# Two-layer modulated convolution and pooling network with product-key expert retrieval

A Trainium2 kernel in raw Bass, and a series of changes to it. Each change is traced through the code, then its result is given.

The kernel runs two layers over 256 tokens in raw engine programs: a gated convolution in layer 0, windowed pooling in layer 1, each followed by product-key expert retrieval, with modulated norms before them and a final norm at the end. SP streams weight tiles through a ring of four; ScalarE rounds each into `high`, VectorE writes the remainder into `low`, and for the projections TensorE multiplies into two alternating `ps` banks. GpSimd adds the gates into a DRAM table and fetches them back, and PSUM buffer `gp` holds the norm sums, the modulation sums and the scattered gates. Counting semaphores order everything: `product`, seeded with 4, frees ring slots, `high_ready` and `low_ready` announce tiles, `evac_dve` and `evac_act`, seeded with 2, free the banks, and `msum_done` and `mod_taken` pass the modulation sums.

## The inputs

The reference program's inputs, by name, type and shape:

~~~text
x: float32 [1, 256, 1024]
c: float32 [1, 1024]
norm1_g: float32 [2, 1024]
norm2_g: float32 [2, 1024]
w_mod: float32 [2, 1024, 6144]
b_mod: float32 [2, 6144]
conv_w_in: float32 [1, 1024, 3072]
conv_w: float32 [1, 3, 1024]
conv_w_out: float32 [1, 1024, 1024]
pool_w_in: float32 [1, 1024, 1024]
pool_w_grp: float32 [1, 4, 256, 256]
pool_scale: float32 [1, 1024]
pool_w_out: float32 [1, 1024, 1024]
peer_w_q: float32 [2, 1024, 2048]
peer_k1: float32 [2, 128, 128]
peer_k2: float32 [2, 128, 128]
peer_u: float32 [2, 16384, 1024]
peer_v: float32 [2, 16384, 1024]
final_g: float32 [1024]
~~~

## The kernel

This version passes the check below. Parts that the changes do not touch are left out, as marked.

~~~python
from contextlib import ExitStack
import concourse.bass as bass
from concourse import mybir
F32 = mybir.dt.float32
F32R = mybir.dt.float32r
BF16 = mybir.dt.bfloat16
U32 = mybir.dt.uint32
ALU = mybir.AluOpType
ACT = mybir.ActivationFunctionType
AX_X = mybir.AxisListType.X
P = 128
D = 1024
DC = D // P
T = 256
TC = T // P
LAYERS = 2
NEXT = 5
MODS = 6
HEADS = 8
KEYS = 128
TOPK = 16
HALF = KEYS // 2
EPS = 1e-6
RING = 4
AHEAD = 3
WINDOWS = (16, 8, 4, 2)
PAD = max(WINDOWS)
TAPS = 3
SET = 8
SETS = P // SET
PAIRS = SET // 2
TURN = 76
FIRST_SET = 80
BANKS = 4
FOLDS = BANKS + KEYS - FIRST_SET
PARTS = 3
CHUNK = 1024
CHUNKS = KEYS * P // CHUNK
WRING = 4
WTILES = 2
GROUPS = KEYS // WTILES
LOWEST = -3.0e38
C_C, C_N1, C_N2 = 0, 8, 24
C_BM = 40
C_CW = C_BM + LAYERS * MODS * DC
C_PS = C_CW + TAPS * DC
C_FG = C_PS + DC
C_IOTA = C_FG + DC
C_EYE = C_IOTA + P
C_CNT = C_EYE + P
SMALL = C_CNT + len(WINDOWS) * PAD
HEAD = [(1, 0, 1), (1, 1, 1), (1, 2, 2), (1, 4, 2), (1, 6, 2), (0, 0, 2), (0, 2, 2), (0, 4, 2), (0, 6, 1), (0, 7, 1)]
STREAM = [[("conv_in", 24), ("conv_out", 8), ("query", 16), ("up", KEYS), ("down", KEYS)],
# ... lines 54 to 62 left out
    def __init__(self, eng, sem):
        self.eng, self.sem, self.n = eng, sem, 0
# ... lines 65 to 68 left out
    def need(self, value):
        self.eng.wait_ge(self.sem, value)
    def link(self, ins):
        self.need(self.did(ins))
def program(nc, small, x_in, k_t, w_mod, conv_in, conv_out, query, up, down, pool_in, pool_group, pool_out,
            x_spill, out):
    AT, TILES = places()
# ... lines 76 to 80 left out
    with ExitStack() as ctx:
        def sb(name, shape, dt):
            return ctx.enter_context(nc.sbuf_tensor(name, shape, dt))
        def sem(name):
            return ctx.enter_context(nc.semaphore(name))
        A = sb("acts", [P, KEYS * T], F32)
# ... lines 87 to 107 left out
        table = [nc.dram_tensor(f"table{n}", (P * KEYS * P, 1), F32, kind="Internal").ap() for n in range(LAYERS)]
# ... lines 109 to 114 left out
        def part(a, n):
            return A[:, a:a + n]
        X = part(0, DC * T).rearrange("p (c t) -> p c t", c=DC)
# ... lines 118 to 120 left out
        keys = part(15360, 2 * P).rearrange("p (s n) -> p s n", s=2)
        B0 = HALF * T
        mhead = part(B0, 2 * DC * D).rearrange("p (m k n) -> p m k n", m=2, k=DC)
        xr = part(13312, DC * T).rearrange("p (c t) -> p c t", c=DC)
        SQ0 = 11264
        sq = part(SQ0, DC * T).rearrange("p (c t) -> p c t", c=DC)
        total = part(10240 + 3 * T, T)
        sd = part(10240, T)
        vp = part(B0, 2 * (T + 2)).rearrange("p (s t) -> p s t", s=2)
        cs = part(B0 + 1024, 2 * T).rearrange("p (s t) -> p s t", s=2)
        cv = part(B0 + 1536, 3 * T).rearrange("p (s t) -> p s t", s=3)
        Z = part(B0 + 2560, DC * T).rearrange("p (c t) -> p c t", c=DC)
        UP = part(B0 + 4864, DC * (PAD + T)).rearrange("p (c t) -> p c t", c=DC)
        W1 = part(B0 + 7168, 2 * (PAD + T)).rearrange("p (c t) -> p c t", c=2)
        W2 = part(B0 + 7936, 2 * (PAD + T)).rearrange("p (c t) -> p c t", c=2)
        WS = part(B0 + 8704, 2 * PAD).rearrange("p (c t) -> p c t", c=2)
        ROWS = TC * HEADS
        E = part(B0, TC * D).rearrange("p (tc n) -> p tc n", tc=TC)
        B1 = TURN * T
        Q = part(B1, 2 * HEADS * T).rearrange("p (n t) -> p n t", n=2 * HEADS)
        S = part(B1 + 4096, ROWS * 2 * KEYS)
        EQ = part(B1 + 8192, 2 * 2 * TOPK * TOPK)
        o = B1 + 9216
        SC = part(o, T)
        FL = part(o + 256, T).bitcast(U32)
        IDX = part(o + 512, 2 * T).bitcast(U32)
        AB = part(o + 1024, 4 * TOPK).bitcast(U32)
        EX = part(o + 1088, 2 * T)
        GT1 = part(o + 1600, P)
        PLACE = part(o + 1600 + P, TOPK)
        SUM = part(o + 1856, ROWS)
        RS = part(o + 1872, ROWS)
# ... lines 153 to 159 left out
        def psum(name, n):
            return ctx.enter_context(nc.psum_tensor(name, [P, n, 512], F32))
# ... lines 162 to 184 left out
        msum_done = sem("msum_done")
        mod_taken = sem("mod_taken")
        const_ready = sem("const_ready")
        cexp = sem("cexp")
        x_ready = sem("x_ready")
        warmed = sem("warmed")
        sq_done, stat_done, sd_done = sem("sq_done"), sem("stat_done"), sem("sd_done")
        xr_done, mh_done, ml_done = sem("xr_done"), sem("mh_done"), sem("ml_done")
        z_ready, freed = sem("z_ready"), sem("freed")
        score_done, score_out = sem("score_done"), sem("score_out")
        soft_in, soft_exp = sem("soft_in"), sem("soft_exp")
        picked, landed, weighed = sem("picked"), sem("landed"), sem("weighed")
        zeroed = [sem(f"zeroed{n}") for n in range(LAYERS)]
# ... lines 198 to 202 left out
        spilled, reloaded = sem("spilled"), sem("reloaded")
        acc_done = sem("acc_done")
        acc_out_act = sem("acc_out_act")
        acc_out_dve = sem("acc_out_dve")
        back = sem("back")
        step = sem("step")
        total_done, half_done = sem("total_done"), sem("half_done")
        stored = sem("stored")
        def tile_row(s):
            return raw[:, s]
        def flat(t):
            return t[:].rearrange("p a b -> p (a b)")
        def side(m):
            return acc[:, m % 4] if m % 4 < 2 else ps[:, m % 4 - 2]
        def turned_back(c):
            b = (ps, acc)[c // 4]
            return b[:, c % 4 // 2, (c % 2) * T:(c % 2 + 1) * T]
        block = ctx.enter_context(nc.Block())
        @block.sync
        def _(sp):
            sp.sem_inc(mtile_used, 2)
            sp.sem_inc(next_used, NEXT)
            sp.dma_start(sm[:], small).then_inc(small_in, 16)
            def load(layer, name, j, s):
                n0 = AT[layer, name]
# ... lines 228 to 231 left out
                src = src[j] if static else src[bass.ds(j, 1)].rearrange("a p n -> (a p) n")
                sp.dma_start(tile_row(s), src).then_inc(raw_full[s], 16)
            def load_mod(layer, m, k, t, slot):
                sp.wait_ge(mtile_used, t + 1)
                sp.dma_start(mtile[:, slot], w_mod[layer, k * P:(k + 1) * P, m * D:(m + 1) * D]
# ... lines 237 to 263 left out
            def run(layer, name, tiles, first=0):
                with sp.Fori(0, tiles // RING) as i:
                    for s in range(RING):
                        load(layer, name, i * RING + (first + s), s)
# ... lines 268 to 310 left out
                    def next_mod(i, q):
                        sp.wait_ge(next_used, i * NEXT + (q + 1))
                        w = w_mod[1, :, q * D:(q + 1) * D].rearrange("(k p) n -> k p n", p=P)
                        sp.dma_start(ntile[:, q], w[bass.ds(i, 1)].rearrange("a p n -> (a p) n")
                                     ).then_inc(next_in[q], 16)
# ... lines 316 to 321 left out
                    with sp.Fori(0, DC - 1) as i:
                        for q in range(8):
                            load(0, "down", i * 8 + (HALF + 8 + q), q % RING)
                            if q < NEXT:
                                next_mod(i + 1, q)
            for n in range(4):
                sp.wait_ge(xr_done, 4 * DC + 2 * n + 2)
                sp.dma_start(out[:, 2 * n * T:(2 * n + 2) * T],
                             A[:, B0 + 2 * n * T:B0 + (2 * n + 2) * T]).then_inc(stored, 16)
            sp.wait_ge(stored, 4 * 16)
        @block.gpsimd
        def _(pool):
            nc.gpsimd.memset(ones[:], 1.0).then_inc(const_ready, 1)
            nc.gpsimd.memset(eps[:], EPS).then_inc(const_ready, 1)
            nc.gpsimd.memset(zeros[:], 0.0).then_inc(const_ready, 1)
            nc.gpsimd.memset(macc[:, 2:MODS].rearrange("p m n -> p (m n)"), 0.0).then_inc(const_ready, 1)
            nc.gpsimd.memset(nothing, 0.0).then_inc(const_ready, 1)
            def add_gates(layer, p):
                pool.wait_ge(picked, layer * HEADS + p + 1)
                if layer or p:
                    pool.wait_ge(landed, 16 * TOPK * (layer * HEADS + p))
                for k in range(TOPK):
                    col = p * TOPK + k
                    nc.gpsimd.indirect_dma_start(
                        table[layer], bass.IndirectOffsetOnAxis(ap=DEST[:, col:col + 1], axis=0),
                        GT0[:, col:col + 1], None,
                        compute_op=ALU.add).then_inc(landed, 16)
            def fetch(layer, i, s, free):
                if free is not None:
                    pool.wait_ge(weighed, free)
                n = WTILES * P
                at = i * (WRING * n) + s * n
                cols = bass.ds(at, n) if not isinstance(at, int) else slice(at, at + n)
                nc.gpsimd.dma_start(wt[s], rows[layer][:, cols]).then_inc(wt_in[s], 16)
            for layer in range(LAYERS):
                pool.wait_ge(zeroed[layer], 16 * CHUNKS)
                for p in range(HEADS):
                    add_gates(layer, p)
                pool.wait_ge(landed, 16 * TOPK * HEADS * (layer + 1))
                for s in range(WRING):
                    if s == 1:
                        pool.wait_ge(product, AT[layer, "down"] + RING)
                    fetch(layer, 0, s, layer * GROUPS - WRING + s + 1 if layer else None)
                with pool.Fori(0, GROUPS // WRING - 1) as i:
                    for s in range(WRING):
                        fetch(layer, i + 1, s, i * WRING + (layer * GROUPS + s + 1))
        @block.scalar
        def _(act):
            act.sem_inc(evac_act, 2)
            act.sem_inc(evac_dve, 2)
            def round_tile(n, s):
                act.wait_ge(product, n + 1)
                nc.scalar.activation(flat(high[s]), tile_row(s), ACT.Copy).then_inc(high_ready, 1)
            def arrived(k, s):
                act.wait_ge(raw_full[s], k * 16)
            def ahead(i, n0, s):
                t = s + AHEAD
                arrived(i + (n0 // RING + t // RING + 1), t % RING)
                round_tile(i * RING + (n0 + t), t % RING)
            def second_half(i, n, bank_, to):
                act.wait_ge(product, i * RING + (n + 1 + RING))
                nc.scalar.activation(to, bank_[:, T:2 * T], ACT.Copy).then_inc(half_out, 1)
            def load_table(func):
                warm_count[0] += 1
                nc.scalar.activation(warm[:], eps[:], func).then_inc(warmed, 1)
                act.wait_ge(warmed, warm_count[0])
            warm_count = [0]
            def square(c):
                nc.scalar.activation(sq[:, c], X[:, c], ACT.Square).then_inc(sq_done, 1)
            def norm(k):
                if k == 0:
                    act.wait_ge(x_in_s, 16)
                    for c in range(DC):
                        square(c)
                elif k % 2:
                    act.dma_start(x_spill, flat2(X)).then_inc(spilled, 16)
                act.wait_ge(stat_done, k + 1)
                nc.scalar.activation(sd, gp[:, 0, T:2 * T], ACT.Sqrt, bias=eps[:, 0:1],
                                     scale=1.0 / D).then_inc(sd_done, 1)
                if k == 4:
                    return
                if k == 0:
                    for n in range(AHEAD):
                        arrived(1, n)
                        nc.scalar.activation(flat(high[n]), tile_row(n), ACT.Copy).then_inc(high_ready, 1)
                shift = mod[:, (3 * (k % 2)) * DC:(3 * (k % 2) + 1) * DC]
                act.wait_ge(mod_taken, (2, 5, 7, 8)[k])
                for c in range(DC):
                    act.wait_ge(xr_done, DC * k + c + 1)
                    nc.scalar.activation(mov_h[:, c], xr[:, c], ACT.Identity,
                                         bias=shift[:, c:c + 1]).then_inc(mh_done, 1)
            def flat2(v):
                return v.rearrange("p c t -> p (c t)")
            def split_z(free, ready):
                for c in range(DC):
                    act.wait_ge(*free(c))
                    act.wait_ge(*ready(c))
                    nc.scalar.activation(mov_h[:, c], Z[:, c], ACT.Copy).then_inc(mh_done, 1)
            def only_round(n0, tiles):
                with act.Fori(0, tiles // RING) as i:
                    for s in range(RING):
                        ahead(i, n0, s)
            def round_and_square(n0, evac0):
                for c in range(DC + 1):
                    if c < DC:
                        ahead(c // RING, n0, c % RING)
                    if c:
                        act.wait_ge(evac_dve, 2 + evac0 + c)
                        nc.scalar.activation(sq[:, c - 1], X[:, c - 1], ACT.Square).then_inc(sq_done, 1)
            act.dma_start(keys, k_t[0]).then_inc(keys_in, 16)
            act.wait_ge(small_in, 16)
            nc.scalar.activation(ctmp[:], sm[:, C_C:C_C + DC], ACT.Exp, scale=-1.0).then_inc(cexp, 1)
            act.wait_ge(const_ready, 2)
            load_table(ACT.Sqrt)
            for layer in range(LAYERS):
                norm_k = 2 * layer
                norm(norm_k)
                if layer == 0:
                    only_round(AT[0, "conv_in"], 24)
                    split_z(lambda c: (freed, c + 1), lambda c: (evac_dve, 2 + 3 * (c + 1)))
                    round_and_square(AT[0, "conv_out"], 24)
                else:
                    n0 = AT[1, "pool_in"]
                    for j in range(8):
                        ahead(j // RING, n0, j % RING)
                        act.wait_ge(product, n0 + j + 1 + RING)
                        nc.scalar.activation(UP[:, j, PAD:PAD + T], ps[:, j % 2, 0:T], ACT.Copy).then_inc(evac_dve, 1)
                    split_z(lambda c: (product, AT[1, "pool_group"] + RING), lambda c: (z_ready, c + 1))
                    n0 = AT[1, "pool_group"]
                    for j in range(4):
                        ahead(0, n0, j)
                        act.wait_ge(product, n0 + j + 1 + RING)
                        for c in range(2 * j, 2 * j + 2):
                            nc.scalar.activation(mov_h[:, c], ps[:, j % 2, (c % 2) * T:(c % 2 + 1) * T], ACT.Copy,
                                                 scale=sm[:, C_PS + c:C_PS + c + 1]).then_inc(mh_done, 1)
                    round_and_square(AT[1, "pool_out"], 44)
                norm(norm_k + 1)
                n0 = AT[layer, "query"]
                load_table(ACT.Gelu)
                for s in range(RING):
                    ahead(0, n0, s)
                    if s < 2:
                        act.wait_ge(product, n0 + s + 1 + RING)
                        nc.scalar.activation(A[:, B1 + s * T:B1 + (s + 1) * T], ps[:, s, 0:T], ACT.Copy
                                             ).then_inc(evac_act, 1)
# ... lines 467 to 503 left out
                def place(i, s):
                    return A[:, bass.ds(i * (RING * T) + (FIRST_SET + s) * T, T)]
# ... lines 506 to 579 left out
        def _(dve):
            steps = Steps(dve, step)
            did, need, link = steps.did, steps.need, steps.link
            def turn(v, n):
                return v.rearrange("p (r n) -> p r n", n=n)
            def rest_of(n):
                if n < TILES:
                    dve.wait_ge(high_ready, n + 1)
                    nc.vector.tensor_tensor(flat(low[n % RING]), tile_row(n % RING),
                                            flat(high[n % RING]).bitcast(F32), ALU.subtract).then_inc(low_ready, 1)
            def slot(n):
                rest_of(n + AHEAD)
# ... lines 592 to 604 left out
            def head_mod(m):
                for n, (block_, k0, ks) in enumerate(HEAD):
                    if block_ == m:
                        dve.wait_ge(mhead_in[n], 16)
                        for k in range(k0, k0 + ks):
                            link(add_mod(m, mhead[:, m, k], k, k == 0))
                dve.sem_inc(macc_done, 1)
            sums = [0]
            def finish_mod(layer, ms):
                sums[0] += 1
                dve.wait_ge(msum_done, sums[0])
                for m in ms:
                    a, b = m * DC, (m + 1) * DC
                    bm = C_BM + layer * MODS * DC
                    ins = nc.vector.tensor_tensor(mod[:, a:b], gp[:, 1, a:b], sm[:, bm + a:bm + b], ALU.add)
                ins.then_inc(mod_taken, 1)
                dve.wait_ge(mod_taken, sums[0])
            def norm(k, shift_last=None):
                g0 = (C_N1, C_N2)[k % 2] + (k // 2) * DC
                if k == 0:
                    head_mod(1)
                dve.wait_ge(sd_done, k + 1)
                link(nc.vector.reciprocal(sd, sd))
                if k == 0:
                    head_mod(0)
                    finish_mod(0, (1,))
                if k == 2:
                    finish_mod(1, (0, 1))
                if k < 4:
                    scale = mod[:, (3 * (k % 2) + 1) * DC:(3 * (k % 2) + 2) * DC]
                    link(nc.vector.scalar_tensor_tensor(gs[:], scale, 1.0, sm[:, g0:g0 + DC], ALU.add, ALU.mult))
                    weight = gs[:]
                else:
                    weight = sm[:, C_FG:C_FG + DC]
                if k == 2:
                    rest_of(AT[1, "pool_in"] + 1)
                if k < 4:
                    shift = mod[:, (3 * (k % 2)) * DC:(3 * (k % 2) + 1) * DC]
                def scaled(c):
                    dst = xr[:, c] if k < 4 else A[:, B0 + c * T:B0 + (c + 1) * T]
                    nc.vector.scalar_tensor_tensor(dst, X[:, c], weight[:, c:c + 1], sd, ALU.mult,
                                                   ALU.mult).then_inc(xr_done, 1)
                def rest(c):
                    moved[0] += 1
                    dve.wait_ge(mh_done, moved[0])
                    nc.vector.scalar_tensor_tensor(mov_l[:, c], xr[:, c], shift[:, c:c + 1],
                                                   mov_h[:, c].bitcast(F32), ALU.add,
                                                   ALU.subtract).then_inc(ml_done, 1)
                for c in range(DC):
                    if k == 0 and c == 2:
                        rest_of(0)
                        shift_last()
                    scaled(c)
                if k == 0:
                    rest_of(1)
                if k == 2:
                    rest_of(AT[1, "pool_in"] + 2)
                if k < 4:
                    for c in range(DC):
                        rest(c)
                if k == 0:
                    rest_of(2)
            moved = [0]
            def split_z(c0=0, c1=DC):
                for c in range(c0, c1):
                    moved[0] += 1
                    dve.wait_ge(mh_done, moved[0])
                    nc.vector.tensor_tensor(mov_l[:, c], Z[:, c], mov_h[:, c].bitcast(F32),
                                            ALU.subtract).then_inc(ml_done, 1)
            def bank(n0, j):
                slot(n0 + j)
                dve.wait_ge(product, n0 + j + 1 + RING)
                return ps[:, j % 2, 0:T]
            def use_mtile(m, k, t, slot_):
                dve.wait_ge(mtile_in[slot_], t)
                add_mod(m, mtile[:, slot_], k, False).then_inc(mtile_used, 1)
            def residual(n0, layer):
                t0 = layer * (DC - 2)
                def add_squares(c):
                    if c >= 2:
                        dve.wait_ge(total_done, t0 + c - 1)
                    dve.wait_ge(sq_done, (2 * layer + 1) * DC + c + 1)
                    nc.vector.tensor_tensor(total, sq[:, 0] if c == 1 else total, sq[:, c],
                                            ALU.add).then_inc(total_done, 1)
                for c in range(DC):
                    slot(n0 + c)
                    if layer == 0:
                        dve.wait_ge(shift2_in[c % 2], (c // 2 + 1) * 16)
                        if c:
                            dve.wait_ge(shift2_used, c)
                        add_mod(3, mhead[:, 1, c], c, c == 0).then_inc(shift2_used, 1)
                    if c >= 2:
                        add_squares(c - 1)
                    if layer == 0 and c in (0, 4):
                        finish_mod(0, (2,) if c == 0 else (4,))
                    dve.wait_ge(product, n0 + c + 1 + RING)
                    nc.vector.scalar_tensor_tensor(X[:, c], ps[:, c % 2, 0:T], mod[:, 2 * DC + c:2 * DC + c + 1],
                                                   X[:, c], ALU.mult, ALU.add).then_inc(evac_dve, 1)
            def retrieval(layer, n0):
                tile = [0]
                def beside():
                    slot(n0 + tile[0])
                    tile[0] += 1
# ... lines 708 to 859 left out
                def number(a, b):
                    return iota[:, a:b].unsqueeze(1).broadcast_to([P, PAIRS, b - a, 2])
# ... lines 862 to 878 left out
            def weigh_first(layer, q):
                dve.wait_ge(wt_in[q % WRING], 16 * (layer * (GROUPS // WRING) + q // WRING + 1))
                a = A[:, WTILES * q * T:WTILES * (q + 1) * T].rearrange("p (g t) -> p g t", t=T)[:, :, 0:P]
                nc.vector.tensor_tensor(a, a, wt[q % WRING].rearrange("p (g t) -> p g t", t=P),
                                        ALU.mult).then_inc(weighed, 1)
            halves = [0]
            def fold(bank_, at):
# ... lines 886 to 888 left out
            def two_sets(half, k):
                for n in range(2):
                    weigh(layer, half, k + n)
                for n in range(2, 4):
                    if k + n < SETS:
                        hots(half, k + n)
            for layer in range(LAYERS):
                if layer == 0:
                    norm(0, lambda: finish_mod(0, (0,)))
                    n0 = AT[0, "conv_in"]
                    link(nc.vector.memset(vp, 0.0))
                    dve.wait_ge(const_ready, 4)
                    for j in range(DC):
                        q = j % 2
                        w = [sm[:, C_CW + k * DC + j:C_CW + k * DC + j + 1] for k in range(TAPS)]
                        p = bank(n0, 3 * j)
                        nc.vector.tensor_copy(cs[:, q], p).then_inc(evac_dve, 1)
                        use_mtile(2, j, (j + 1) * 16, 0)
                        p = bank(n0, 3 * j + 1)
                        dve.wait_ge(evac_dve, 2 + 3 * j + 1)
                        nc.vector.tensor_tensor(vp[:, q, 2:2 + T], p, cs[:, q], ALU.mult).then_inc(evac_dve, 1)
                        dve.wait_ge(evac_dve, 2 + 3 * j + 2)
                        link(nc.vector.tensor_scalar(cv[:, 0], vp[:, q, 0:T], w[0], None, ALU.mult))
                        link(nc.vector.scalar_tensor_tensor(cv[:, 1], vp[:, q, 1:1 + T], w[1], cv[:, 0],
# ... lines 913 to 916 left out
                        if j == DC - 1:
                            split_z(0, DC - 1)
                        dve.wait_ge(product, n0 + 3 * j + 3 + RING)
                        need(three)
                        nc.vector.tensor_tensor(Z[:, j], ps[:, (3 * j + 2) % 2, 0:T], cv[:, 2],
                                                ALU.mult).then_inc(evac_dve, 1)
                        if j == DC - 1:
                            split_z(DC - 1)
                        use_mtile(4, j, (j + 1) * 16, 1)
                        dve.wait_ge(mtile_used, 2 + 2 * j + 2)
                    residual(AT[0, "conv_out"], 0)
                    finish_mod(0, (3,))
                    norm(1)
                else:
                    norm(2)
                    n0 = AT[1, "pool_in"]
                    link(nc.vector.memset(UP[:, :, 0:PAD], 0.0))
                    for g, w in enumerate(WINDOWS):
                        for j in (2 * g, 2 * g + 1):
                            slot(n0 + j)
                        dve.wait_ge(evac_dve, 2 + 32 + 2 * g + 2)
                        src, span, spare = UP[:, 2 * g:2 * g + 2], 1, [W1, W2]
                        end = PAD + T
# ... lines 940 to 969 left out
                for j in range(16):
# ... lines 971 to 973 left out
                    if j >= 2:
                        fold(ps[:, j % 2], B1 + j * T).then_inc(evac_act, 1)
                    if j % 2:
                        k = j // 2
# ... lines 978 to 981 left out
                def low_weight(g):
                    if g < KEYS:
                        s = g % RING
                        dve.wait_ge(wh_ready, g + (layer * KEYS + 1))
                        nc.vector.tensor_tensor(mov_l[:, s], A[:, g * T:(g + 1) * T], mov_h[:, s].bitcast(F32),
                                                ALU.subtract).then_inc(wl_ready, 1)
                n0 = AT[layer, "up"]
                retrieval(layer, n0)
                hots(0, 0)
                hots(0, 1)
                dve.wait_ge(evac_act, 2 + layer * (16 + KEYS) + 16 + HALF)
                k = 0
                for j in range(FIRST_SET, KEYS):
                    if j == KEYS - 1:
                        weigh_first(layer, 0)
                        for g in range(2):
                            low_weight(g)
                    slot(n0 + j)
                    fold(side(j - FIRST_SET), j * T).then_inc(folded, 1)
                    place = (j - FIRST_SET) % 6
# ... lines 1002 to 1015 left out
                for j in range(HALF):
                    slot(n0 + j)
                    if j + AHEAD < HALF:
                        low_weight(j + AHEAD)
                    if j + 2 < GROUPS:
                        weigh_first(layer, j + 2)
                    if j % 8 == (2 if j >= 8 else 3):
                        two_sets(1, j // 8 * 2)
                for g in range(AHEAD):
                    low_weight(HALF + g)
                for j in range(HALF - AHEAD):
                    slot(n0 + HALF + j)
                    low_weight(HALF + j + AHEAD)
# ... lines 1029 to 1037 left out
                def add_to_x(c0):
                    for c in range(c0, c0 + DC // 2):
                        if c % 2 == 0:
                            dve.wait_ge(back, (layer * DC + c) // 2 + 1)
                        nc.vector.scalar_tensor_tensor(X[:, c], turned_back(c),
                                                       mod[:, 5 * DC + c:5 * DC + c + 1], X[:, c],
                                                       ALU.mult, ALU.add).then_inc(x_ready, 1)
                dve.wait_ge(acc_done, 3 * layer + 2)
                evac(1)
# ... lines 1047 to 1061 left out
        def _(pe):
            pe.sem_inc(product, RING)
            pe.wait_ge(const_ready, 3)
            sums = [0]
            def mod_products(m, c0=0, c1=DC):
                for c in range(c0, c1):
                    ins = nc.tensor.matmul(gp[:, 1, m * DC + c:m * DC + c + 1], macc[:, m, c * P:(c + 1) * P],
                                           ones[:, 0:1], start=True, stop=True)
                return ins
            def sum_mod(ms):
                if sums[0]:
                    pe.wait_ge(mod_taken, sums[0])
                sums[0] += 1
                for m in ms:
                    ins = mod_products(m)
                ins.then_inc(msum_done, 1)
            def keep_warm(n):
                for _ in range(n):
                    nc.tensor.matmul(acc[:, 3, 0:P], zeros[:], zeros[:], start=True, stop=True)
            def token_sums(src, first, last):
                ins = nc.tensor.matmul(gp[:, 0, T:2 * T], ones[:], src, start=first, stop=last,
                                       skip_group_check=True)
                if last:
                    ins.then_inc(stat_done, 1)
            def square_sums(k, c0, c1):
                for c in range(c0, c1):
                    pe.wait_ge(sq_done, DC * k + c + 1)
                    token_sums(sq[:, c], c == 0, c == DC - 1)
            def total_sums(k):
                pe.wait_ge(total_done, (k // 2 + 1) * (DC - 2))
                token_sums(total, True, False)
                square_sums(k, DC - 1, DC)
            moved = [0]
            def moving(c):
                pe.wait_ge(ml_done, moved[0] * DC + c + 1)
            def first_two(layer, name, evac, evac0):
                late = name == "conv_in"
                pe.wait_ge(low_ready, AT[layer, name] + (1 if late else 2))
                pe.wait_ge(evac, evac0 + 2)
                def one(s, w, m, c, first, last):
                    return nc.tensor.matmul(ps[:, s, 0:T], w[s][:, c], m[:, c], start=first, stop=last)
                for c in range(DC):
# ... lines 1104 to 1108 left out
                if late:
                    pe.wait_ge(low_ready, AT[layer, name] + 2)
                    for c in range(DC):
                        one(1, low, mov_h, c, False, False)
                lag = DC // 2
                for c in range(DC + lag):
                    if c < DC:
                        moving(c)
                        ins = one(0, high, mov_l, c, False, c == DC - 1)
                        if c == DC - 1:
                            ins.then_inc(product, 1)
                    if c >= lag:
                        ins = one(1, high, mov_l, c - lag, False, c - lag == DC - 1)
# ... lines 1122 to 1144 left out
            def project(layer, name, i, s, evac, evac0, last=False):
# ... lines 1146 to 1158 left out
                else:
                    ins.then_inc(product, 1)
            def run(layer, name, tiles, evac, evac0, behind_norm=False):
                if behind_norm:
                    first_two(layer, name, evac, evac0)
                for s in range(2 if behind_norm else 0, RING):
                    project(layer, name, 0, s, evac, evac0)
                n = tiles // RING - 2
                if n:
                    with pe.Fori(0, n) as i:
                        for s in range(RING):
                            project(layer, name, i, RING + s, evac, evac0)
                for s in range(tiles - RING, tiles):
                    project(layer, name, 0, s, evac, evac0, name == "conv_in" and s == tiles - 1)
                if name != "query":
                    moved[0] += 1
            for layer in range(LAYERS):
                out_act = layer * (16 + KEYS)
                if layer == 0:
                    square_sums(0, 0, DC)
                    pe.wait_ge(macc_done, 1)
                    sum_mod((1,))
                if layer == 1:
                    keep_warm(13)
                if layer == 0:
                    keep_warm(80)
                    pe.wait_ge(macc_done, 2)
                    sum_mod((0,))
                    keep_warm(20)
# ... lines 1188 to 1191 left out
                        project(0, "conv_out", j // RING, j % RING, evac_dve, 24)
                        if j == 3:
                            pe.wait_ge(mtile_used, 2 + 2 * DC)
                            sum_mod((4,))
                    moved[0] += 1
                    pe.wait_ge(shift2_used, DC)
                    sum_mod((3,))
                    total_sums(1)
                else:
                    pe.wait_ge(evac_act, 2 + out_act)
                    run(1, "pool_in", 8, evac_dve, 32, True)
                    sum_mod((2, 3))
                    for s in range(RING):
                        pe.wait_ge(low_ready, AT[1, "pool_group"] + s + 1)
                        pe.wait_ge(evac_dve, 40 + s + 1)
                        for oc in range(2):
                            for kc in range(2):
                                pe.wait_ge(ml_done, moved[0] * DC + 2 * s + kc + 1)
                                ins = three(ps[:, s % 2, oc * T:(oc + 1) * T], s, 2 * oc + kc, 2 * s + kc,
                                            kc == 0, kc == 1)
                        ins.then_inc(product, 1)
                    moved[0] += 1
                    sum_mod((4,))
                    run(1, "pool_out", 8, evac_dve, 44)
                    total_sums(3)
                keep_warm(17)
                run(layer, "query", 16, evac_act, out_act, True)
                n0 = AT[layer, "up"]
                def up_tile(i, first, s, per=RING):
                    pe.wait_ge(low_ready, i * per + (n0 + first + s + 1))
                    pe.wait_ge(evac_act, i * per + (out_act + 16 + first + s + 1))
                    for c in range(DC):
                        ins = three(ps[:, s % 2, 0:T], s % RING, c, c, c == 0, c == DC - 1)
                    ins.then_inc(product, 1)
                def scores(n):
                    if n == 0:
                        pe.wait_ge(evac_act, 2 + out_act + 16)
                        pe.wait_ge(keys_in, 16 * (layer + 1))
                    elif n == 1:
                        pe.wait_ge(mod_taken, sums[0])
                    else:
                        pe.wait_ge(score_out, 8 * layer + n - 1)
# ... lines 1234 to 1238 left out
                def scatter(half, i, k, per=0):
                    k0 = (2 * layer + half) * SETS
                    u = k % 2
                    pe.wait_ge(hot1_ready, i * per + (k0 + k + 1))
                    for j in range(SET):
                        for n in range(PARTS):
                            ins = nc.tensor.matmul(gp[:, u, j * HALF:(j + 1) * HALF], hot2[:, u, j // 2, :, j % 2],
                                                   hot1[:, u, j // 2, n, :, j % 2], start=(n == 0),
                                                   stop=(n == PARTS - 1))
                    ins.then_inc(scattered, 1)
# ... lines 1249 to 1283 left out
                for half in range(2):
                    def down_banks(s, banks, closing, opening=False):
# ... lines 1286 to 1294 left out
                        return ins
                    def arrived(i, s, per=RING):
                        pe.wait_ge(low_ready, i * per + (n0 + half * HALF + s + 1))
                        pe.wait_ge(wl_ready, i * per + (layer * KEYS + half * HALF + s + 1))
                    def down_tile(i, s, per=RING, opening=False):
                        arrived(i, s, per)
                        down_banks(s % RING, range(4), False, opening).then_inc(product, 1)
                    if half == 0:
                        for s in range(8):
                            down_tile(0, s, 8, s == 0)
                            if s == 2:
                                scatter(1, 0, 0, 2)
                                scatter(1, 0, 1, 2)
                        with pe.Fori(0, HALF // 8 - 1) as i:
                            for s in range(8):
                                down_tile(i, 8 + s, 8)
                                if s == 1:
                                    scatter(1, i, 2, 2)
                                    scatter(1, i, 3, 2)
                    else:
# ... lines 1315 to 1317 left out
                        for s in range(RING):
                            down_tile(HALF // RING - 2, s)
                            if layer == 0 and s == 3:
                                pe.wait_ge(next_used, NEXT + NEXT * (DC - 1) + 2)
                                pe.wait_ge(weighted, 2 * SETS)
                                pe.wait_ge(mod_taken, sums[0])
                                sums[0] += 1
                                mod_products(0)
# ... lines 1326 to 1328 left out
                def next_scale(c0, c1):
                    if layer == 0:
                        ins = mod_products(1, c0, c1)
                        if c1 == DC:
                            ins.then_inc(msum_done, 1)
                def turn_back(c0):
                    pe.wait_ge(acc_out_act, 2 * layer + c0 // 4 + 1)
# ... lines 1336 to 1342 left out
                for s in range(RING):
                    down_banks(s, (2, 3), s == RING - 1).then_inc(product, 1)
                    if s == 0:
                        turn_back(0)
                pe.wait_ge(half_done, (layer + 1) * (DC // 2 - 1))
                token_sums(total, True, False)
                next_scale(0, 2)
                turn_back(DC // 2)
                next_scale(2, 5)
                square_sums(2 * layer + 2, DC // 2, DC)
                next_scale(5, DC)
                keep_warm(12 if layer else 4)
def kernel(**inputs):
    import numpy as np
    import concourse.bacc as bacc
    from concourse.bass_utils import run_bass_kernel_spmd
    a = {k: np.asarray(v) for k, v in inputs.items()}
    def chunks(v):
        v = v.reshape(-1, DC, P)
        return v.transpose(2, 0, 1).reshape(P, -1)
    def tiles(w):
        k, n = w.shape
        return w.reshape(k // P, P, n // P, P).transpose(2, 1, 0, 3).reshape(n // P, P, k)
    groups = len(WINDOWS)
    pool_in = tiles(a["pool_w_in"][0]).reshape(groups, -1, P, D)[::-1].reshape(DC, P, D)
    pool_scale = a["pool_scale"].reshape(groups, -1)[::-1].reshape(1, D)
    pool_out = a["pool_w_out"][0].reshape(groups, -1, D)[::-1].reshape(D, D)
    counts = np.array([[1.0 / min(t + 1, w) for t in range(PAD)] for w in WINDOWS], np.float32).reshape(1, -1)
    small = np.concatenate([
        chunks(a["c"]), chunks(a["norm1_g"]), chunks(a["norm2_g"]), chunks(a["b_mod"]), chunks(a["conv_w"]),
        chunks(pool_scale), chunks(a["final_g"]),
        np.broadcast_to(np.arange(P, dtype=np.float32), (P, P)), np.eye(P, dtype=np.float32),
        np.broadcast_to(counts, (P, counts.size))], axis=1)
    order = [g * DC + j for j in range(DC) for g in (1, 2, 0)]
    grp = a["pool_w_grp"][0][::-1].reshape(4, 2, P, 2, P).transpose(0, 2, 3, 1, 4).reshape(4, P, 4 * P)
    arrays = {
        "small": small,
        "x_t": a["x"][0].T.reshape(DC, P, T).transpose(1, 0, 2).reshape(P, DC * T),
        "k_t": np.stack([a["peer_k1"].transpose(0, 2, 1), a["peer_k2"].transpose(0, 2, 1)], axis=2),
        "w_mod": a["w_mod"],
        "conv_in": tiles(a["conv_w_in"][0])[order],
        "conv_out": tiles(a["conv_w_out"][0]),
        "query": np.stack([tiles(w) for w in a["peer_w_q"]]),
        "up": a["peer_u"].reshape(LAYERS, KEYS, P, DC, P).transpose(0, 1, 4, 3, 2).reshape(LAYERS, KEYS, P, D),
        "down": a["peer_v"].reshape(LAYERS, KEYS, P, D),
        "pool_in": pool_in,
        "pool_group": np.concatenate([grp, np.zeros_like(grp)], axis=2),
        "pool_out": tiles(pool_out),
    }
    nc = bacc.Bacc("TRN2", target_bir_lowering=False, num_devices=1)
    args = []
    for name, v in arrays.items():
        arrays[name] = v = np.ascontiguousarray(v)
        args.append(nc.dram_tensor(name, v.shape, mybir.dt.from_np(v.dtype), kind="ExternalInput").ap())
    x_spill = nc.dram_tensor("x_spill", (P, DC * T), F32, kind="Internal").ap()
    out = nc.dram_tensor("out", (P, DC * T), F32, kind="ExternalOutput").ap()
    program(nc, *args, x_spill, out)
    r = run_bass_kernel_spmd(nc, [arrays], core_ids=[0])
    got = np.asarray(r.results[0]["out"])
    return got.reshape(P, DC, T).transpose(2, 1, 0).reshape(1, T, D)
~~~

## The check

Each version is built for the chip and then run in the instruction-level simulator with its race detector on. The run must end, and the outputs must be finite and agree with the reference within bounds. A version can fail by a data race (a PSUM bank conflict among them), a semaphore race, a deadlock, NaN or inf, wrong values, a read of memory that it has not written, or a refusal by the build. The simulator fills memory that was never written with NaN and refuses most reads of bytes that still belong to an earlier tile.

## Change 1, to the kernel above

~~~diff
--- before.py
+++ after.py
@@ -124,8 +124,10 @@
         xr = part(13312, DC * T).rearrange("p (c t) -> p c t", c=DC)
         SQ0 = 11264
         sq = part(SQ0, DC * T).rearrange("p (c t) -> p c t", c=DC)
+        sd = part(10240, TC)
+        rstd = part(10240 + TC, TC)
         total = part(10240 + 3 * T, T)
-        sd = part(10240, T)
+        diag = part(10240 + 2 * TC, T).rearrange("p (c t) -> p c t", c=TC)
         vp = part(B0, 2 * (T + 2)).rearrange("p (s t) -> p s t", s=2)
         cs = part(B0 + 1024, 2 * T).rearrange("p (s t) -> p s t", s=2)
         cv = part(B0 + 1536, 3 * T).rearrange("p (s t) -> p s t", s=3)
@@ -206,6 +208,7 @@
         acc_out_dve = sem("acc_out_dve")
         back = sem("back")
         step = sem("step")
+        diag_done, spread_done = sem("diag_done"), sem("spread_done")
         total_done, half_done = sem("total_done"), sem("half_done")
         stored = sem("stored")
         def tile_row(s):
@@ -396,7 +399,7 @@
                 elif k % 2:
                     act.dma_start(x_spill, flat2(X)).then_inc(spilled, 16)
                 act.wait_ge(stat_done, k + 1)
-                nc.scalar.activation(sd, gp[:, 0, T:2 * T], ACT.Sqrt, bias=eps[:, 0:1],
+                nc.scalar.activation(sd, gp[:, 0, 0:TC], ACT.Sqrt, bias=eps[:, 0:1],
                                      scale=1.0 / D).then_inc(sd_done, 1)
                 if k == 4:
                     return
@@ -624,7 +627,10 @@
                 if k == 0:
                     head_mod(1)
                 dve.wait_ge(sd_done, k + 1)
-                link(nc.vector.reciprocal(sd, sd))
+                link(nc.vector.reciprocal(rstd, sd))
+                for tc in range(TC):
+                    nc.vector.tensor_scalar(diag[:, tc], eye, rstd[:, tc:tc + 1], None, ALU.mult
+                                            ).then_inc(diag_done, 1)
                 if k == 0:
                     head_mod(0)
                     finish_mod(0, (1,))
@@ -636,13 +642,16 @@
                     weight = gs[:]
                 else:
                     weight = sm[:, C_FG:C_FG + DC]
+                if k == 0:
+                    rest_of(0)
                 if k == 2:
                     rest_of(AT[1, "pool_in"] + 1)
+                dve.wait_ge(spread_done, k + 1)
                 if k < 4:
                     shift = mod[:, (3 * (k % 2)) * DC:(3 * (k % 2) + 1) * DC]
                 def scaled(c):
                     dst = xr[:, c] if k < 4 else A[:, B0 + c * T:B0 + (c + 1) * T]
-                    nc.vector.scalar_tensor_tensor(dst, X[:, c], weight[:, c:c + 1], sd, ALU.mult,
+                    nc.vector.scalar_tensor_tensor(dst, X[:, c], weight[:, c:c + 1], gp[:, 0, T:2 * T], ALU.mult,
                                                    ALU.mult).then_inc(xr_done, 1)
                 def rest(c):
                     moved[0] += 1
@@ -651,8 +660,7 @@
                                                    mov_h[:, c].bitcast(F32), ALU.add,
                                                    ALU.subtract).then_inc(ml_done, 1)
                 for c in range(DC):
-                    if k == 0 and c == 2:
-                        rest_of(0)
+                    if k == 0 and c == DC // 2:
                         shift_last()
                     scaled(c)
                 if k == 0:
@@ -1019,7 +1027,7 @@
                         low_weight(j + AHEAD)
                     if j + 2 < GROUPS:
                         weigh_first(layer, j + 2)
-                    if j % 8 == (2 if j >= 8 else 3):
+                    if j % 8 == 2:
                         two_sets(1, j // 8 * 2)
                 for g in range(AHEAD):
                     low_weight(HALF + g)
@@ -1079,8 +1087,9 @@
                 for _ in range(n):
                     nc.tensor.matmul(acc[:, 3, 0:P], zeros[:], zeros[:], start=True, stop=True)
             def token_sums(src, first, last):
-                ins = nc.tensor.matmul(gp[:, 0, T:2 * T], ones[:], src, start=first, stop=last,
-                                       skip_group_check=True)
+                for tc in range(TC):
+                    ins = nc.tensor.matmul(gp[:, 0, tc:tc + 1], src[:, tc * P:(tc + 1) * P], ones[:, 0:1],
+                                           start=(first and tc == 0), stop=last, skip_group_check=True)
                 if last:
                     ins.then_inc(stat_done, 1)
             def square_sums(k, c0, c1):
@@ -1091,6 +1100,12 @@
                 pe.wait_ge(total_done, (k // 2 + 1) * (DC - 2))
                 token_sums(total, True, False)
                 square_sums(k, DC - 1, DC)
+            def spread(k):
+                for tc in range(TC):
+                    pe.wait_ge(diag_done, TC * k + tc + 1)
+                    ins = nc.tensor.matmul(gp[:, 0, T + tc * P:T + (tc + 1) * P], ones[:], diag[:, tc],
+                                           start=True, stop=True)
+                ins.then_inc(spread_done, 1)
             moved = [0]
             def moving(c):
                 pe.wait_ge(ml_done, moved[0] * DC + c + 1)
@@ -1178,6 +1193,7 @@
                     square_sums(0, 0, DC)
                     pe.wait_ge(macc_done, 1)
                     sum_mod((1,))
+                spread(2 * layer)
                 if layer == 1:
                     keep_warm(13)
                 if layer == 0:
@@ -1214,7 +1230,9 @@
                     sum_mod((4,))
                     run(1, "pool_out", 8, evac_dve, 44)
                     total_sums(3)
-                keep_warm(17)
+                keep_warm(12)
+                spread(2 * layer + 1)
+                keep_warm(13)
                 run(layer, "query", 16, evac_act, out_act, True)
                 n0 = AT[layer, "up"]
                 def up_tile(i, first, s, per=RING):
@@ -1302,7 +1320,7 @@
                     if half == 0:
                         for s in range(8):
                             down_tile(0, s, 8, s == 0)
-                            if s == 2:
+                            if s == 1:
                                 scatter(1, 0, 0, 2)
                                 scatter(1, 0, 1, 2)
                         with pe.Fori(0, HALF // 8 - 1) as i:
@@ -1352,6 +1370,7 @@
                 square_sums(2 * layer + 2, DC // 2, DC)
                 next_scale(5, DC)
                 keep_warm(12 if layer else 4)
+            spread(4)
 def kernel(**inputs):
     import numpy as np
     import concourse.bacc as bacc
~~~

The change sums squares into per-token columns of `gp[:, 0]`, takes `sd` and `rstd` on those columns, broadcasts `rstd` through `diag` and `spread`, and moves the first `two_sets` and `scatter` one tile earlier. Two things are to be checked: whether both columns accumulate correctly under the single `start` in `token_sums`, and whether `scatter` at `s == 1` and `two_sets` at `j % 8 == 2` never wait on each other.

`token_sums` issues one matmul per `tc`, two in all, into `gp[:, 0, tc:tc + 1]`, with `start=(first and tc == 0)`. `gp[:, 0]` is 512 fp32 values, one bank. The Trainium skill's PSUM page says that a starting matmul clears the bank's written bits, and that one without start overwrites where the bit is clear and adds where it is set. The first chunk therefore fills column 0, overwrites column 1, and later chunks add to both. `spread` starts again in that bank only behind `diag_done`, which VectorE raises after `sd_done`, when ScalarE has read both columns.

VectorE's `slot(n0 + 2)` needs tile 5 rounded, and `round_tile` waits on `product` for tile 1. TensorE issues both scatters directly behind tile 1. They wait for `hot1_ready` at `k0 + 1` and `k0 + 2`; `two_sets(1, 0)` builds sets 2 and 3, so it feeds neither. Tiles 0 and 1 take `low_weight(0)` and `low_weight(1)` from the preceding loop. Sets 2 and 3 are scattered after tile 9 and weighed at `j == 10`. No circle forms.

Verdict: it passes the check.

Result: the version passed the check.

## Change 2, on top of change 1

~~~diff
--- before.py
+++ after.py
@@ -440,7 +440,18 @@
                 norm_k = 2 * layer
                 norm(norm_k)
                 if layer == 0:
-                    only_round(AT[0, "conv_in"], 24)
+                    n0 = AT[0, "conv_in"]
+                    with act.Fori(0, 2) as i:
+                        for s in range(12):
+                            t = s + AHEAD
+                            arrived(i * 3 + (n0 // RING + t // RING + 1), t % RING)
+                            act.wait_ge(product, i * 12 + (n0 + t + 1))
+                            nc.scalar.activation(flat(high[t % RING]), tile_row(t % RING), ACT.Copy
+                                                 ).then_inc(high_ready, 1)
+                            if s % 3 == 0:
+                                act.wait_ge(product, i * 12 + (n0 + s + 1 + RING))
+                                nc.scalar.activation(cs[:, s // 3 % 2], ps[:, s % 2, 0:T], ACT.Copy
+                                                     ).then_inc(evac_dve, 1)
                     split_z(lambda c: (freed, c + 1), lambda c: (evac_dve, 2 + 3 * (c + 1)))
                     round_and_square(AT[0, "conv_out"], 24)
                 else:
@@ -634,6 +645,8 @@
                 if k == 0:
                     head_mod(0)
                     finish_mod(0, (1,))
+                if k == 1:
+                    finish_mod(0, (3,))
                 if k == 2:
                     finish_mod(1, (0, 1))
                 if k < 4:
@@ -642,8 +655,6 @@
                     weight = gs[:]
                 else:
                     weight = sm[:, C_FG:C_FG + DC]
-                if k == 0:
-                    rest_of(0)
                 if k == 2:
                     rest_of(AT[1, "pool_in"] + 1)
                 dve.wait_ge(spread_done, k + 1)
@@ -660,7 +671,8 @@
                                                    mov_h[:, c].bitcast(F32), ALU.add,
                                                    ALU.subtract).then_inc(ml_done, 1)
                 for c in range(DC):
-                    if k == 0 and c == DC // 2:
+                    if k == 0 and c == 2:
+                        rest_of(0)
                         shift_last()
                     scaled(c)
                 if k == 0:
@@ -909,8 +921,7 @@
                     for j in range(DC):
                         q = j % 2
                         w = [sm[:, C_CW + k * DC + j:C_CW + k * DC + j + 1] for k in range(TAPS)]
-                        p = bank(n0, 3 * j)
-                        nc.vector.tensor_copy(cs[:, q], p).then_inc(evac_dve, 1)
+                        slot(n0 + 3 * j)
                         use_mtile(2, j, (j + 1) * 16, 0)
                         p = bank(n0, 3 * j + 1)
                         dve.wait_ge(evac_dve, 2 + 3 * j + 1)
@@ -933,7 +944,6 @@
                         use_mtile(4, j, (j + 1) * 16, 1)
                         dve.wait_ge(mtile_used, 2 + 2 * j + 2)
                     residual(AT[0, "conv_out"], 0)
-                    finish_mod(0, (3,))
                     norm(1)
                 else:
                     norm(2)
@@ -1027,7 +1037,7 @@
                         low_weight(j + AHEAD)
                     if j + 2 < GROUPS:
                         weigh_first(layer, j + 2)
-                    if j % 8 == 2:
+                    if j % 8 == (2 if j >= 8 else 3):
                         two_sets(1, j // 8 * 2)
                 for g in range(AHEAD):
                     low_weight(HALF + g)
@@ -1211,8 +1221,11 @@
                             sum_mod((4,))
                     moved[0] += 1
                     pe.wait_ge(shift2_used, DC)
-                    sum_mod((3,))
+                    pe.wait_ge(mod_taken, sums[0])
+                    sums[0] += 1
+                    mod_products(3, 0, 3)
                     total_sums(1)
+                    mod_products(3, 3, DC).then_inc(msum_done, 1)
                 else:
                     pe.wait_ge(evac_act, 2 + out_act)
                     run(1, "pool_in", 8, evac_dve, 32, True)
@@ -1230,7 +1243,7 @@
                     sum_mod((4,))
                     run(1, "pool_out", 8, evac_dve, 44)
                     total_sums(3)
-                keep_warm(12)
+                keep_warm(12 if layer else 2)
                 spread(2 * layer + 1)
                 keep_warm(13)
                 run(layer, "query", 16, evac_act, out_act, True)
@@ -1320,7 +1333,7 @@
                     if half == 0:
                         for s in range(8):
                             down_tile(0, s, 8, s == 0)
-                            if s == 1:
+                            if s == 2:
                                 scatter(1, 0, 0, 2)
                                 scatter(1, 0, 1, 2)
                         with pe.Fori(0, HALF // 8 - 1) as i:
~~~

The change moves the `cs` evacuation of `conv_in` from VectorE to ScalarE, splits `mod_products(3)` around `total_sums(1)`, moves `finish_mod(0, (3,))` into `norm`, and shifts several calls and one warm-up count. Two things are to be checked: whether every `evac_dve` count still names the tiles actually evacuated, and whether `finish_mod(0, (3,))` reads `gp[:, 1]` only after all its columns for that sum are written.

`evac_dve` is seeded with 2 and now has two writers in `conv_in`: ScalarE for tile 3j, VectorE for tiles 3j+1 and 3j+2. Tiles alternate over `ps[:, t % 2]`, and `pool_group` prints the counting rule, `pe.wait_ge(evac_dve, 40 + s + 1)`. Tile 4 of `conv_in` reuses tile 2's bank, so the value 5 must mean that tiles 0, 1 and 2 are emptied.

ScalarE's copy of tile 3 waits only on `product`. TensorE can finish tile 3 once tile 1's bank is free and `slot(n0)` has made its low part; both come before VectorE's `Z[:, 0]` product, which still has the `cv` steps ahead of it. Nothing orders ScalarE's increment for tile 3 after VectorE's for tile 2. From 4, either one can make 5. If ScalarE does, TensorE overwrites `ps[:, 0]` while tile 2 is unread. This is a semaphore race on `evac_dve`.

`msum_done` rises with column 7 of module 3, TensorE's matmuls complete in order, and `finish_mod` waits for it, so that read is sound.

Verdict: it fails with a semaphore race.

Result: the version failed with a semaphore race.

~~~text
SemaphoreRace: Activation (I-1921) increments semaphore 107:evac_dve from 5 to 6 and is not ordered after PE (I-8820)'s wait for it >= 5, which can be met by DVE (I-4259) (incremented it to 5) and also by this update: on hardware the wait may pass after either.
~~~

## Change 3, on top of change 1

~~~diff
--- before.py
+++ after.py
@@ -634,6 +634,8 @@
                 if k == 0:
                     head_mod(0)
                     finish_mod(0, (1,))
+                if k == 1:
+                    finish_mod(0, (3,))
                 if k == 2:
                     finish_mod(1, (0, 1))
                 if k < 4:
@@ -642,8 +644,6 @@
                     weight = gs[:]
                 else:
                     weight = sm[:, C_FG:C_FG + DC]
-                if k == 0:
-                    rest_of(0)
                 if k == 2:
                     rest_of(AT[1, "pool_in"] + 1)
                 dve.wait_ge(spread_done, k + 1)
@@ -660,7 +660,8 @@
                                                    mov_h[:, c].bitcast(F32), ALU.add,
                                                    ALU.subtract).then_inc(ml_done, 1)
                 for c in range(DC):
-                    if k == 0 and c == DC // 2:
+                    if k == 0 and c == 2:
+                        rest_of(0)
                         shift_last()
                     scaled(c)
                 if k == 0:
@@ -933,7 +934,6 @@
                         use_mtile(4, j, (j + 1) * 16, 1)
                         dve.wait_ge(mtile_used, 2 + 2 * j + 2)
                     residual(AT[0, "conv_out"], 0)
-                    finish_mod(0, (3,))
                     norm(1)
                 else:
                     norm(2)
@@ -1027,7 +1027,7 @@
                         low_weight(j + AHEAD)
                     if j + 2 < GROUPS:
                         weigh_first(layer, j + 2)
-                    if j % 8 == 2:
+                    if j % 8 == (2 if j >= 8 else 3):
                         two_sets(1, j // 8 * 2)
                 for g in range(AHEAD):
                     low_weight(HALF + g)
@@ -1211,8 +1211,11 @@
                             sum_mod((4,))
                     moved[0] += 1
                     pe.wait_ge(shift2_used, DC)
-                    sum_mod((3,))
+                    pe.wait_ge(mod_taken, sums[0])
+                    sums[0] += 1
+                    mod_products(3, 0, 3)
                     total_sums(1)
+                    mod_products(3, 3, DC).then_inc(msum_done, 1)
                 else:
                     pe.wait_ge(evac_act, 2 + out_act)
                     run(1, "pool_in", 8, evac_dve, 32, True)
@@ -1230,7 +1233,7 @@
                     sum_mod((4,))
                     run(1, "pool_out", 8, evac_dve, 44)
                     total_sums(3)
-                keep_warm(12)
+                keep_warm(12 if layer else 2)
                 spread(2 * layer + 1)
                 keep_warm(13)
                 run(layer, "query", 16, evac_act, out_act, True)
@@ -1320,7 +1323,7 @@
                     if half == 0:
                         for s in range(8):
                             down_tile(0, s, 8, s == 0)
-                            if s == 1:
+                            if s == 2:
                                 scatter(1, 0, 0, 2)
                                 scatter(1, 0, 1, 2)
                         with pe.Fori(0, HALF // 8 - 1) as i:
~~~

The change splits `mod_products(3)` around `total_sums(1)`, moves `finish_mod(0, (3,))` into `norm` after the `diag` writes, and shifts `rest_of(0)`, `shift_last`, the first `two_sets` and `scatter`, and a warm-up count. Two things are to be checked: whether `msum_done` rises only after all columns of module 3 are in `gp[:, 1]`, and whether the waits on `diag_done`, `spread_done` and `msum_done` form no cycle.

`mod_products(3, 0, 3)` writes columns 0 to 2 of module 3 in `gp[:, 1]`, `total_sums(1)` then writes `gp[:, 0]`, another bank, and `mod_products(3, 3, DC)` writes columns 3 to 7. `then_inc(msum_done, 1)` sits on the matmul of column 7. The Trainium skill's TensorE page says that matmuls complete in program order, so all eight columns are there when the count rises. Their input is complete too, through `pe.wait_ge(shift2_used, DC)`, and the wait on `mod_taken` protects VectorE's previous read of that bank.

In `norm(1)` VectorE waits for `sd_done`, writes both `diag` halves, raising `diag_done` to 4, and only then waits for `msum_done`. TensorE raises `msum_done` before `spread(1)`, needing `total_done` 6 and `sq_done` 16, which come from `residual` and ScalarE's squares. `spread(1)` waits for `diag_done` 3 and 4, posted before VectorE waits for `msum_done`; its `spread_done` is awaited by VectorE last. ScalarE's wait for `mod_taken` 5 follows its `Sqrt`. Each wait points backwards, so no cycle closes.

Verdict: it passes the check.

Result: the version passed the check.

## Change 4, to the kernel above

~~~diff
--- before.py
+++ after.py
@@ -188,6 +188,7 @@
         cexp = sem("cexp")
         x_ready = sem("x_ready")
         warmed = sem("warmed")
+        final_g, inverse, pool_scaled = sem("final_g"), sem("inverse"), sem("pool_scaled")
         sq_done, stat_done, sd_done = sem("sq_done"), sem("stat_done"), sem("sd_done")
         xr_done, mh_done, ml_done = sem("xr_done"), sem("mh_done"), sem("ml_done")
         z_ready, freed = sem("z_ready"), sem("freed")
@@ -325,7 +326,10 @@
                             if q < NEXT:
                                 next_mod(i + 1, q)
             for n in range(4):
-                sp.wait_ge(xr_done, 4 * DC + 2 * n + 2)
+                if n < 3:
+                    sp.wait_ge(xr_done, 4 * DC + 2 * n + 2)
+                else:
+                    sp.wait_ge(pool_scaled, 2)
                 sp.dma_start(out[:, 2 * n * T:(2 * n + 2) * T],
                              A[:, B0 + 2 * n * T:B0 + (2 * n + 2) * T]).then_inc(stored, 16)
             sp.wait_ge(stored, 4 * 16)
@@ -365,6 +369,11 @@
                 with pool.Fori(0, GROUPS // WRING - 1) as i:
                     for s in range(WRING):
                         fetch(layer, i + 1, s, i * WRING + (layer * GROUPS + s + 1))
+            pool.wait_ge(inverse, 1)
+            for c in (DC - 2, DC - 1):
+                pool.wait_ge(final_g, c - (DC - 2) + 1)
+                y = A[:, B0 + c * T:B0 + (c + 1) * T]
+                nc.gpsimd.tensor_tensor(y, y, sd, ALU.mult).then_inc(pool_scaled, 1)
         @block.scalar
         def _(act):
             act.sem_inc(evac_act, 2)
@@ -399,6 +408,9 @@
                 nc.scalar.activation(sd, gp[:, 0, T:2 * T], ACT.Sqrt, bias=eps[:, 0:1],
                                      scale=1.0 / D).then_inc(sd_done, 1)
                 if k == 4:
+                    for c in (DC - 2, DC - 1):
+                        nc.scalar.activation(A[:, B0 + c * T:B0 + (c + 1) * T], X[:, c], ACT.Copy,
+                                             scale=sm[:, C_FG + c:C_FG + c + 1]).then_inc(final_g, 1)
                     return
                 if k == 0:
                     for n in range(AHEAD):
@@ -625,6 +637,8 @@
                     head_mod(1)
                 dve.wait_ge(sd_done, k + 1)
                 link(nc.vector.reciprocal(sd, sd))
+                if k == 4:
+                    dve.sem_inc(inverse, 1)
                 if k == 0:
                     head_mod(0)
                     finish_mod(0, (1,))
@@ -650,7 +664,7 @@
                     nc.vector.scalar_tensor_tensor(mov_l[:, c], xr[:, c], shift[:, c:c + 1],
                                                    mov_h[:, c].bitcast(F32), ALU.add,
                                                    ALU.subtract).then_inc(ml_done, 1)
-                for c in range(DC):
+                for c in range(DC if k < 4 else DC - 2):
                     if k == 0 and c == 2:
                         rest_of(0)
                         shift_last()
~~~

The change gives the last two final-norm chunks to ScalarE, which multiplies `X` by the gain, and GpSimd, which multiplies the result by `sd` before the last store. Two things are to be checked: whether `inverse` rises only after the reciprocal in `sd` has landed, and whether ScalarE's writes at `B0` come after every earlier use of those columns and the final update of `X`.

`sd` is inverted in place by `link(nc.vector.reciprocal(sd, sd))`. `link` passes what `did` returns to `need`, which is `eng.wait_ge`, so VectorE stands still until the reciprocal has completed; `dve.sem_inc(inverse, 1)` comes behind that wait. GpSimd waits for `inverse` 1, then for `final_g` 1 and 2, each attached to the activation that writes its chunk. Only SBUF is read.

ScalarE writes columns `B0 + 1536` to `B0 + 2048` after `stat_done` 5. TensorE raises that on its last `token_sums`, behind every down tile and both `turn_back` calls, and its matmuls complete in order. Those columns are expert tiles 70 and 71, whose down tiles waited for `wl_ready`, hence for VectorE's reads in `low_weight`. The last sums also wait for `sq_done` 40, the squares of the updated `X[:, 7]`, so `X` is final.

VectorE now finishes six chunks, bringing `xr_done` to 38; SP's first three stores wait for 34, 36 and 38, and the fourth for `pool_scaled` 2, one per GpSimd product. Every count is reached.

Verdict: it passes the check.

Result: the version passed the check.

## Change 5, on top of change 3

~~~diff
--- before.py
+++ after.py
@@ -440,7 +440,19 @@
                 norm_k = 2 * layer
                 norm(norm_k)
                 if layer == 0:
-                    only_round(AT[0, "conv_in"], 24)
+                    n0 = AT[0, "conv_in"]
+                    with act.Fori(0, 2) as i:
+                        for s in range(12):
+                            t = s + AHEAD
+                            arrived(i * 3 + (n0 // RING + t // RING + 1), t % RING)
+                            act.wait_ge(product, i * 12 + (n0 + t + 1))
+                            nc.scalar.activation(flat(high[t % RING]), tile_row(t % RING), ACT.Copy
+                                                 ).then_inc(high_ready, 1)
+                            if s % 3 == 0:
+                                act.wait_ge(evac_dve, i * 12 + (2 + s))
+                                act.wait_ge(product, i * 12 + (n0 + s + 1 + RING))
+                                nc.scalar.activation(cs[:, s // 3 % 2], ps[:, s % 2, 0:T], ACT.Copy
+                                                     ).then_inc(evac_dve, 1)
                     split_z(lambda c: (freed, c + 1), lambda c: (evac_dve, 2 + 3 * (c + 1)))
                     round_and_square(AT[0, "conv_out"], 24)
                 else:
@@ -910,8 +922,7 @@
                     for j in range(DC):
                         q = j % 2
                         w = [sm[:, C_CW + k * DC + j:C_CW + k * DC + j + 1] for k in range(TAPS)]
-                        p = bank(n0, 3 * j)
-                        nc.vector.tensor_copy(cs[:, q], p).then_inc(evac_dve, 1)
+                        slot(n0 + 3 * j)
                         use_mtile(2, j, (j + 1) * 16, 0)
                         p = bank(n0, 3 * j + 1)
                         dve.wait_ge(evac_dve, 2 + 3 * j + 1)
~~~

The change moves the `cs` evacuation of `conv_in` from VectorE to ScalarE, inside a loop of twelve tiles that waits on `evac_dve` and `product` before each copy. Two things are to be checked: whether the increments of `evac_dve` by both engines come in tile order, and whether ScalarE's wait on `evac_dve` cannot block the `high_ready` increments that VectorE's `slot` needs.

ScalarE's copy of tile 3j, with j = 4i + s // 3, waits for `evac_dve` at `i * 12 + (2 + s)`, which is 2 + 3j, and raises it by one. VectorE's `vp` product waits for `2 + 3 * j + 1` and raises it; the `Z` product follows its wait for `2 + 3 * j + 2` and raises it to 2 + 3j + 3. That is the value for which ScalarE's next copy waits. Each increment is ordered behind the one before, so the values stand for tiles in order, and a `cs` half is rewritten only after its reader two rounds back.

For tile g = 3j ScalarE rounds tile g + 3 first, so `high_ready` stands at `n0` + g + 4 before it waits. The wait needs the `Z` product of tile g - 1. A `slot` up to tile g - 1 reaches `rest_of` of tile g + 2, which needs g + 3 only. The following `product` wait needs tile g, whose low part came from `slot` of tile g - 3. VectorE therefore always gets far enough to release ScalarE, and nothing stalls.

Verdict: it passes the check.

Result: the version passed the check.
